# A change to a kernel

A Trainium2 kernel in Tile. Each change is traced through the code before it is run; then its result is given, and at the end why.

## The inputs

From the reference program:

~~~python
D_MODEL = 1024
BATCH = 1
SEQ = 512
DEPTH = 2
HEAD_DIM = 64
A_HEADS = 4
B_HEADS = 6
C_Q_HEADS = 6
C_KV_HEADS = 2
C_GROUP = C_Q_HEADS // C_KV_HEADS
A_W = A_HEADS * HEAD_DIM
B_W = B_HEADS * HEAD_DIM
C_W = C_Q_HEADS * HEAD_DIM
C_KV_W = C_KV_HEADS * HEAD_DIM
Q_BLOCK = 128
BAND_BLOCK = 128
SWA_WINDOW = 128
DILATED_PATTERNS = ((128, 1), (512, 4), (2048, 16))
ROPE_THETA = 10000.0
RMS_EPS = 1e-6
SPLIT_SIZES = (A_W, A_W, A_W, A_HEADS, A_W,
               B_W, B_W, B_W, B_W,
               C_W, C_KV_W, C_KV_W, C_W,
               D_MODEL, D_MODEL, D_MODEL)
IN_COLS = sum(SPLIT_SIZES)
kernel_name = "hybrid_fox_dilated_swa_gated_block"
_drawn_inputs = setup_inputs
def setup_inputs(seed: int = 0) -> dict:
    key = jax.random.key(seed)
    ks = jax.random.split(key, 10)
    f32 = jnp.float32
    x = jax.random.normal(ks[0], (BATCH, SEQ, D_MODEL), f32)
    norm_g = 1.0 + 0.05 * jax.random.normal(ks[1], (DEPTH, D_MODEL), f32)
    w_in = jax.random.normal(ks[2], (DEPTH, D_MODEL, IN_COLS), f32) * D_MODEL ** -0.5
    b_forget = 2.5 + 0.5 * jax.random.normal(ks[3], (DEPTH, A_HEADS), f32)
    sinks = 0.5 * jax.random.normal(ks[4], (DEPTH, C_Q_HEADS), f32)
    w_br_a = jax.random.normal(ks[5], (DEPTH, A_W, D_MODEL), f32) * A_W ** -0.5
    w_br_b = jax.random.normal(ks[6], (DEPTH, B_W, D_MODEL), f32) * B_W ** -0.5
    w_br_c = jax.random.normal(ks[7], (DEPTH, C_W, D_MODEL), f32) * C_W ** -0.5
    w_out = jax.random.normal(ks[8], (DEPTH, D_MODEL, D_MODEL), f32) * D_MODEL ** -0.5
    final_norm_g = 1.0 + 0.05 * jax.random.normal(ks[9], (D_MODEL,), f32)
    return {"x": x, "norm_g": norm_g, "w_in": w_in, "b_forget": b_forget, "sinks": sinks,
            "w_br_a": w_br_a, "w_br_b": w_br_b, "w_br_c": w_br_c, "w_out": w_out,
            "final_norm_g": final_norm_g}
def setup_inputs(seed=0):
    import zlib
    import numpy as np
    out = dict(_drawn_inputs(seed))
    spreads = {}
    factors = {'norm_g': 2.834, 'sinks': 8.0}
    for name, (base, spread) in spreads.items():
        noise = np.random.default_rng([zlib.crc32(name.encode()), seed]).standard_normal(out[name].shape)
        drawn = base * np.exp(spread * noise) if base else spread * noise
        out[name] = __import__('jax').numpy.asarray(drawn.astype(out[name].dtype))
    for name, factor in factors.items():
        out[name] = (out[name] * factor).astype(out[name].dtype)
    return out
~~~

## The kernel

This version passes the check below.

~~~python
from contextlib import ExitStack
import concourse.bass as bass
import concourse.tile as tile
from concourse import mybir
from concourse._compat import with_exitstack
F32 = mybir.dt.float32
F32R = mybir.dt.float32r
I32 = mybir.dt.int32
AF = mybir.ActivationFunctionType
ALU = mybir.AluOpType
P = 128
S = 512
D = 1024
L = 2
KT = 8
HD = 64
EPS = 1e-6
BIG = 1e30
COL = dict(qa=0, ka=256, va=512, fa=768, za=772, qb=1028, kb=1412, vb=1796, zb=2180,
           qc=2564, kc=2948, vc=3076, zc=3204, ga=3588, gb=4612, gc=5636)
NBR = (2, 3, 3)
CH = 520
RING = 6
def _chunks():
    out = []
    for l in range(L):
        for k in range(KT):
            out.append((("v", l, k), 512))
        for j in range(4):
            out.append((("f", l, j), 520))
        cols = []
        for n, w in (("qa", 2), ("ka", 2), ("za", 2), ("qb", 3), ("kb", 3), ("zb", 3),
                     ("qc", 3), ("kc", 1), ("zc", 3), ("ga", 8), ("gb", 8), ("gc", 8)):
            cols += [COL[n] + P * i for i in range(w)]
        for c in cols:
            for h in range(2):
                out.append((("u", l, c, h), 512))
        for br in range(3):
            for i in range(8):
                out.append((("p", l, br, i), P * NBR[br]))
        for e in range(8):
            for h in range(2):
                out.append((("o", l, e, h), 512))
    return out
def _offsets():
    off, at = {}, 0
    for key, n in _chunks():
        off[key] = (at, n)
        at += P * n
    return off, at
@with_exitstack
def tile_trunk(ctx: ExitStack, tc: tile.TileContext, xT, wpk, gT, gfT, bfg, snk,
               mask_a, mask_b, mask_c, ident_d, upper_d, cos_d, sin_d, out):
    nc = tc.nc
    off, _ = _offsets()
    sb = ctx.enter_context(tc.tile_pool(name="sb", bufs=1))
    pp = ctx.enter_context(tc.tile_pool(name="pp", bufs=1, space=bass.MemoryType.PSUM))
    ctx.enter_context(tc.manual_schedule())
    uid = [0]
    def T(shape, dt, tag, bufs=1):
        uid[0] += 1
        return sb.tile(shape, dt, tag=tag, name=f"{tag}_{uid[0]}", bufs=bufs)
    def PS(tag, bufs):
        uid[0] += 1
        return pp.tile([P, S], F32, tag=tag, name=f"{tag}_{uid[0]}", bufs=bufs)
    def mm_bank():
        return PS("mm", 3)
    def att_bank():
        return PS("att", 4)
    def pv_bank():
        return PS("pv", 1)
    def tmp():
        return T([P, S], F32, "tmp", 7)
    def rd(ap):
        return ap.bitcast(F32)
    def const(src, shape, tag):
        t = T(shape, F32, tag)
        nc.sync.dma_start(t, src)
        return t
    g_sb = T([P, L, KT], F32, "g")
    nc.scalar.dma_start(g_sb, gT)
    x1d = tc.dram_tile([P, KT, S], F32, name="x1d")
    ones = T([P, 1], F32, "ones")
    nc.vector.memset(ones, 1.0)
    items = []
    def step(pe, chunks=()):
        items.append((list(chunks), pe))
    def do(*fns):
        for fn in fns:
            if fn is not None:
                items.append((None, fn))
    def mm3(ps, wh, wl, xh, xl, first, last):
        nc.tensor.matmul(ps, wh, xh, start=first, stop=False)
        nc.tensor.matmul(ps, wh, xl, start=False, stop=False)
        nc.tensor.matmul(ps, wl, xh, start=False, stop=last)
    def unit(l, col):
        return [("u", l, col, h) for h in range(2)]
    def run_unit(HL, xh, xl):
        ps = mm_bank()
        for k in range(KT):
            wh, wl = HL[k // 4]
            c = (k % 4) * P
            mm3(ps, wh[:, c:c + P], wl[:, c:c + P], xh[k], xl[k], k == 0, k == KT - 1)
        return ps
    XH, XL = [None] * KT, [None] * KT
    st = {}
    def split_x(x, l, k, parts=1):
        XH[k] = T([P, S], F32R, f"xh{k}")
        XL[k] = T([P, S], F32R, f"xl{k}")
        g = g_sb[:, l, k:k + 1]
        w = S // parts
        for c in range(0, S, w):
            c = slice(c, c + w)
            nc.scalar.activation(XH[k][:, c], x[:, c], AF.Copy, scale=g)
        for c in range(0, S, w):
            c = slice(c, c + w)
            nc.vector.scalar_tensor_tensor(XL[k][:, c], x[:, c], g, rd(XH[k][:, c]),
                                           op0=ALU.mult, op1=ALU.subtract)
    def square_sum(x, k):
        if k == 0:
            st["acc"] = T([P, S], F32, "ys", 2)
            nc.scalar.activation(st["acc"], x, AF.Square)
        else:
            sq = tmp()
            nc.scalar.activation(sq, x, AF.Square)
            eng = nc.vector if k == KT - 1 else nc.gpsimd
            eng.tensor_tensor(st["acc"], st["acc"], sq, op=ALU.add)
    def rms_pe(_, tbs=range(4), acc="acc"):
        ps = st["ss"] = pv_bank()
        for n, tb in enumerate(tbs):
            nc.tensor.matmul(ps[:, tb:tb + 1], st[acc][:, n * P:(n + 1) * P], ones,
                             start=True, stop=True)
    def rms_post(tbs=range(4)):
        c = slice(tbs[0], tbs[-1] + 1)
        v, t, vh = (T([P, 4], F32, n)[:, c] for n in ("rv", "rt", "rh"))
        seed = T([P, 4], I32, "r0")[:, c]
        st["r"] = T([P, 4], F32, "r")
        r = st["r"][:, c]
        nc.vector.tensor_scalar(v, st["ss"][:, c], 1.0 / D, EPS, op0=ALU.mult, op1=ALU.add)
        nc.vector.tensor_scalar(seed, v.bitcast(I32), -0.5, float(0x5F3759DF), op0=ALU.mult, op1=ALU.add)
        nc.vector.tensor_scalar(vh, v, -0.5, None, op0=ALU.mult)
        y = seed.bitcast(F32)
        for _ in range(3):
            nc.vector.tensor_tensor(t, y, y, op=ALU.mult)
            nc.vector.tensor_tensor(t, t, vh, op=ALU.mult)
            nc.vector.scalar_tensor_tensor(r, t, 1.5, y, op0=ALU.add, op1=ALU.mult)
            y = r
    def rbc_pe(_, tbs=range(4)):
        ps = st["rb"] = pv_bank()
        for n, tb in enumerate(tbs):
            nc.tensor.transpose(ps[:, n * P:(n + 1) * P],
                                st["r"][:, tb:tb + 1].to_broadcast([P, P]), st["ident"])
    def rbc_post():
        rbc = st["rbc"] = T([P, S], F32, "rbc")
        nc.scalar.copy(rbc, st["rb"])
    def v_item(l, k):
        def pe(HL):
            if k == 0:
                st["vb"] = [att_bank() for _ in range(4)]
            wh, wl = HL[0]
            for tb in range(4):
                xh, xl = XH[k][:, tb * P:(tb + 1) * P], XL[k][:, tb * P:(tb + 1) * P]
                ps = st["vb"][tb]
                nc.tensor.matmul(ps, xh, wh[:, :S], start=k == 0, stop=False)
                nc.tensor.matmul(ps, xh, wl[:, :S], start=False, stop=False)
                nc.tensor.matmul(ps, xl, wh[:, :S], start=False, stop=k == KT - 1)
        step(pe, [("v", l, k)])
    def vbc_evac():
        st["VB"] = []
        for tb in range(4):
            t = T([P, 8, P], F32R, f"vb{tb}")
            ps = st["vb"][tb].rearrange("p (h d) -> p h d", h=8)
            r = st["r"][:, tb:tb + 1]
            nc.scalar.activation(t[:, :, :HD], ps, AF.Copy, scale=r)
            nc.vector.scalar_tensor_tensor(t[:, :, HD:], ps, r, rd(t[:, :, :HD]),
                                           op0=ALU.mult, op1=ALU.subtract)
            st["VB"].append(t)
    def va_item(l):
        W = 260
        def one(HL, tb, ps):
            n = 0
            for j in range(4):
                wh, wl = HL[j]
                for kk in range(2):
                    k = 2 * j + kk
                    xh, xl = XH[k][:, tb * P:(tb + 1) * P], XL[k][:, tb * P:(tb + 1) * P]
                    w = slice(kk * W, (kk + 1) * W)
                    nc.tensor.matmul(ps[:, :W], xh, wh[:, w], start=k == 0, stop=False)
                    nc.tensor.matmul(ps[:, :W], xh, wl[:, w], start=False, stop=False)
                    nc.tensor.matmul(ps[:, :W], xl, wh[:, w], start=False, stop=k == KT - 1)
        def pe(HL):
            st["va"] = []
            for tb in range(4):
                ps = att_bank() if tb == 3 else mm_bank()
                one(HL, tb, ps)
                st["va"].append(ps)
        def post():
            st["VA"] = []
            f = st["f"] = T([P, 4, 4], F32, "f")
            for tb in range(4):
                t = T([P, 4, P], F32R, f"va{tb}")
                ps = st["va"][tb]
                p3 = ps[:, :256].rearrange("p (h d) -> p h d", h=4)
                r = st["r"][:, tb:tb + 1]
                nc.vector.scalar_tensor_tensor(f[:, tb, :], ps[:, 256:260], r,
                                               st["bf"][:, 4 * l:4 * l + 4],
                                               op0=ALU.mult, op1=ALU.add)
                nc.scalar.activation(t[:, :, :HD], p3, AF.Copy, scale=r)
                nc.vector.scalar_tensor_tensor(t[:, :, HD:], p3, r, rd(t[:, :, :HD]),
                                               op0=ALU.mult, op1=ALU.subtract)
                st["VA"].append(t)
            e = T([P, 4, 4], F32, "fe")
            nc.scalar.activation(e, f, AF.Abs)
            nc.scalar.activation(e, e, AF.Exp, scale=-1.0)
            nc.scalar.activation(e, e, AF.Ln, bias=1.0)
            lf = st["lf"] = T([P, 4, 4], F32, "lf")
            nc.vector.scalar_tensor_tensor(lf, f, 0.0, e, op0=ALU.min, op1=ALU.subtract)
        return pe, post, [("f", l, j) for j in range(4)]
    def cum_pe(_):
        ps = st["cu"] = pv_bank()
        lf = st["lf"]
        o3 = ps[:, 0:16].rearrange("p (b h) -> p b h", b=4)
        nc.tensor.matmul(ps[:, 0:16], st["upper"], lf.rearrange("p b h -> p (b h)"),
                         start=True, stop=False)
        ob = ones.to_broadcast([P, P])
        for b in range(3):
            n = 3 - b
            nc.tensor.matmul(o3[:, b + 1:4, :], ob, lf[:, b:b + 1, :].to_broadcast([P, n, 4]),
                             start=False, stop=b == 2)
    def cum_post():
        c8 = T([P, 16], F32, "c8")
        ch = T([P, 16], F32R, "ch")
        cc = st["cc"] = T([P, 16, 2], F32, "cc")
        nc.vector.tensor_scalar(c8, st["cu"][:, 0:16], -8.0, None, op0=ALU.mult)
        nc.vector.tensor_copy(ch, c8)
        nc.vector.tensor_copy(cc[:, :, 0], rd(ch))
        nc.vector.tensor_tensor(cc[:, :, 1], c8, rd(ch), op=ALU.subtract)
    def crow_prep(p):
        cb = st["cb"] = T([P, 4, P], F32, "tmp", 7)
        cc = st["cc"].rearrange("p (b h) t -> p b h t", b=4)
        c4 = cb.rearrange("p b (w r) -> p b w r", w=4)
        for n, h in ((0, 2 * p + 1), (2, 2 * p)):
            nc.vector.tensor_copy(c4[:, :, n:n + 2, :],
                                  cc[:, :, h, :].unsqueeze(3).to_broadcast([P, 4, 2, 32]))
    def crow_item(p):
        def pe(_):
            ps = st["cr"] = mm_bank()
            for tb in range(4):
                nc.tensor.transpose(ps[:, tb * P:(tb + 1) * P], st["cb"][:, tb, :], st["ident"])
        def post():
            ps = st["cr"]
            nc.scalar.copy(st["K2", 2 * p][HD:, :], ps[HD:, :])
            nc.scalar.copy(st["K2", 2 * p + 1][:HD, :], ps[:HD, :])
        return pe, post
    def qk_tile():
        return T([P, S], F32R, "qk", 12)
    def plain(ps):
        t = tmp()
        nc.vector.tensor_tensor(t, ps, st["rbc"], op=ALU.mult)
        return t
    def rope_1(ps):
        t, sw = plain(ps), tmp()
        for a, b in ((0, 32), (32, 0), (64, 96), (96, 64)):
            nc.sync.dma_start(sw[a:a + 32, :], t[b:b + 32, :])
        return t, sw
    def rope_2(t, sw):
        nc.gpsimd.tensor_tensor(sw, sw, st["sin"], op=ALU.mult)
        nc.vector.tensor_tensor(t, t, st["cos"], op=ALU.mult)
        nc.vector.tensor_tensor(t, t, sw, op=ALU.add)
    def q_fill(t, h, aug):
        for o in range(2):
            a, b = slice(HD * o, HD * o + HD), slice(HD - HD * o, 2 * HD - HD * o)
            q = st["QS", h + o] = qk_tile()
            if aug:
                q2 = st["Q2", h + o] = qk_tile()
                nc.gpsimd.memset(rd(q2[b, :]), 1.0 / 32)
            nc.scalar.copy(q[a, :], t[a, :])
            nc.vector.tensor_tensor(q[b, :], t[a, :], rd(q[a, :]), op=ALU.subtract)
            if aug:
                nc.scalar.copy(q2[a, :], t[a, :])
    def k_fill(t, h, aug):
        for o in range(2):
            a, b = slice(HD * o, HD * o + HD), slice(HD - HD * o, 2 * HD - HD * o)
            kh = st["KH", h + o] = qk_tile()
            k2 = st["K2", h + o] = qk_tile()
            nc.scalar.copy(kh[a, :], t[a, :])
            nc.vector.tensor_tensor(k2[a, :], t[a, :], rd(kh[a, :]), op=ALU.subtract)
            nc.scalar.copy(kh[b, :], t[a, :])
            if not aug:
                nc.gpsimd.tensor_tensor(k2[b, :], t[a, :], rd(kh[a, :]), op=ALU.subtract)
    def qk_item(l, kind, n, h):
        rope = kind[1] != "a"
        fill = q_fill if kind[0] == "q" else k_fill
        d = {}
        def pe(HL):
            d["ps"] = run_unit(HL, XH, XL)
        def p1():
            if rope:
                d["t"], d["sw"] = rope_1(d["ps"])
            else:
                d["t"] = plain(d["ps"])
        def p2():
            fill(d["t"], h, True)
        def p3():
            rope_2(d["t"], d["sw"])
            fill(d["t"], h, False)
        return unit(l, COL[kind] + P * n), pe, p1, None if rope else p2, p3 if rope else None
    def z_item(l, kind, n, pair):
        d = {}
        def pe(HL):
            d["ps"] = run_unit(HL, XH, XL)
        def p1():
            zr = d["zr"] = tmp()
            nc.vector.scalar_tensor_tensor(zr, d["ps"], 0.25, st["rbc"], op0=ALU.mult, op1=ALU.mult)
            sz = st["sz", pair] = T([P, S], F32, "sz", 2)
            nc.scalar.activation(sz, zr, AF.Tanh, scale=2.0)
        def p2():
            sz = st["sz", pair]
            nc.vector.scalar_tensor_tensor(sz, sz, 1.0, d["zr"], op0=ALU.add, op1=ALU.mult)
        return unit(l, COL[kind] + P * n), pe, p1, p2, None
    NSB = (2, 2, 3, 4)
    def s_item(l, h):
        d = {}
        band = h >= 10
        def pe(_):
            q = st["QS", h]
            q2 = st["Q2", h] if h < 4 else q
            kv = h if not band else 100 + (h - 10) // 3
            kh, k2 = st["KH", kv], st["K2", kv]
            d["ps"] = []
            def blk(ps, i, a, n):
                qs = slice(i * P, (i + 1) * P)
                nc.tensor.matmul(ps, q[:, qs], kh[:, a:a + n], start=True, stop=False)
                nc.tensor.matmul(ps, q2[:, qs], k2[:, a:a + n], start=False, stop=True)
            if band:
                for b in range(2):
                    bank = att_bank()
                    for j in range(2):
                        i = 2 * b + j
                        blk(bank[:, j * 256:(j + 1) * 256], i, max(0, i - 1) * P, 256)
                    d["ps"] += [bank[:, 0:P] if b == 0 else bank[:, 0:256], bank[:, 256:512]]
            else:
                bank = att_bank()
                blk(bank[:, 0:256], 0, 0, 256)
                blk(bank[:, 256:512], 1, 0, 256)
                d["ps"] += [bank[:, 0:P], bank[:, 256:512]]
                for i, n in ((2, 384), (3, 512)):
                    bank = att_bank()
                    blk(bank[:, :n], i, 0, n)
                    d["ps"].append(bank[:, :n])
        def post():
            pt = st["P"] = T([P, 1280], F32, "P")
            ng = T([P, 4], F32, "ng", 2)
            den = T([P, 4], F32, "den", 2)
            at = 0
            blks = []
            for i in range(4):
                n = d["ps"][i].shape[-1]
                if band:
                    m = st["mc"][:, 256 - n:256]
                    init = st["nsnk"][:, l * 6 + h - 10:l * 6 + h - 9]
                else:
                    m = st["ma" if h < 4 else "mb"][:, 384 - P * i:512]
                    init = 3.0e38
                pb = pt[:, at:at + n]
                nc.vector.tensor_tensor_reduce(pb, d["ps"][i], m, -0.125, init, ALU.add, ALU.min,
                                               accum_out=ng[:, i:i + 1])
                nc.scalar.activation(pb, pb, AF.Exp, bias=ng[:, i:i + 1], scale=-1.0,
                                     accum_out=den[:, i:i + 1])
                blks.append(pb)
                at += n
            es = None
            if band:
                es = T([P, 4], F32, "es", 2)
                nc.scalar.activation(es, ng, AF.Exp, bias=st["snk"][:, l * 6 + h - 10:l * 6 + h - 9])
            d["x"] = (den, es, blks)
        def scale():
            den, es, blks = d["x"]
            if True:
                if band:
                    nc.vector.tensor_tensor(den, den, es, op=ALU.add)
                nc.vector.reciprocal(den, den)
                for i in range(4):
                    nc.vector.tensor_scalar(blks[i], blks[i], den[:, i:i + 1], None, op0=ALU.mult)
        return pe, post, scale
    def t_item(h):
        d = {}
        band = h >= 10
        def pe(_):
            pt = st["P"]
            def tr(ps, c, src):
                nc.tensor.transpose(ps[:, c * P:(c + 1) * P], pt[:, src * P:(src + 1) * P], st["ident"])
            if band:
                b0, b1 = att_bank(), att_bank()
                diag = lambda i: 0 if i == 0 else 2 * i
                prev = lambda i: 2 * i - 1
                for c, s in enumerate((diag(3), diag(1), prev(2))):
                    tr(b0, c, s)
                for c, s in enumerate((diag(2), prev(3), diag(0), prev(1))):
                    tr(b1, c, s)
                d["bk"] = [(b0, 384, 128), (b1, 512, 512)]
            else:
                at = (0, 1, 3, 6)
                b0, b1, b2 = att_bank(), att_bank(), att_bank()
                for i in range(4):
                    tr(b0, i, at[i])
                tr(b1, 0, at[3] + 3)
                for i in range(1, 4):
                    tr(b1, i, at[i] + 1)
                for i in range(2, 4):
                    tr(b2, i - 2, at[i] + 2)
                d["bk"] = [(b0, 512, 896), (b1, 512, 128), (b2, 256, 640)]
        def post():
            for bk, n, o in d["bk"]:
                hh = st["PH"][:, o:o + n]
                nc.scalar.copy(hh, bk[:, :n])
                nc.vector.tensor_tensor(st["PL"][:, o:o + n], bk[:, :n], rd(hh), op=ALU.subtract)
        return pe, post
    def pv_item(l, h, pair):
        d = {}
        band = h >= 10
        def pe(_):
            ps = d["ps"] = pv_bank()
            if h < 4:
                v = [st["VA"][j][:, h, :] for j in range(4)]
            else:
                n = h - 4 if not band else 6 + (h - 10) // 3
                v = [st["VB"][j][:, n, :] for j in range(4)]
            if band:
                plan = ((0, 768, 0, 256), (2, 512, 256, 256), (1, 256, 128, 256), (3, 0, 256, 256))
            else:
                plan = ((0, 896, 0, 512), (1, 256, 128, 384), (2, 640, 256, 256), (3, 0, 256, 256))
            for w, src in enumerate((st["PH"], st["PL"])):
                for m, (j, o, q, n) in enumerate(plan):
                    nc.tensor.matmul(ps[:, q:q + n], v[j], src[:, o:o + n],
                                     start=w == 0 and m == 0, stop=w == 1 and m == 3)
        o = h % 2
        def copy():
            yl = d["yl"] = tmp()
            nc.scalar.copy(yl[:HD, :], d["ps"][HD:, :])
        def plus():
            if o == 0:
                st["ys"] = T([P, S], F32, "ys", 2)
            nc.vector.tensor_tensor(st["ys"][HD * o:HD * o + HD, :], d["ps"][:HD, :], d["yl"][:HD, :], op=ALU.add)
        def rest():
            ys = st["ys"]
            nc.vector.tensor_tensor(ys, ys, st["sz", pair], op=ALU.mult)
            yh = T([P, S], F32R, "y", 12)
            yo = T([P, S], F32R, "y", 12)
            nc.scalar.copy(yh, ys)
            nc.vector.tensor_tensor(yo, ys, rd(yh), op=ALU.subtract)
            st["Y", pair] = (yh, yo)
        return pe, copy, plus, rest if o else None
    def m_item(l, br, i):
        base = (0, 2, 5)[br]
        d = {}
        def pe(HL):
            d["g"] = run_unit(HL, XH, XL)
            ps = d["p"] = mm_bank()
            wh, wl = HL[2]
            n = NBR[br]
            for kk in range(n):
                yh, yo = st["Y", base + kk]
                mm3(ps, wh[:, kk * P:(kk + 1) * P], wl[:, kk * P:(kk + 1) * P], yh, yo,
                    kk == 0, kk == n - 1)
        def p1():
            gr = d["gr"] = tmp()
            nc.vector.tensor_tensor(gr, d["g"], st["rbc"], op=ALU.mult)
            nc.scalar.activation(gr, gr, AF.Tanh, scale=0.5)
        def p2():
            gr = d["gr"]
            if br == 0:
                m = st["M", i] = T([P, S], F32, "mg", 8)
                nc.vector.scalar_tensor_tensor(m, gr, 1.0, d["p"], op0=ALU.add, op1=ALU.mult)
                return
            m = st["M", i]
            nc.vector.scalar_tensor_tensor(gr, gr, 1.0, d["p"], op0=ALU.add, op1=ALU.mult)
            if br == 1:
                nc.gpsimd.tensor_tensor(m, m, gr, op=ALU.add)
                return
            nc.vector.tensor_tensor(m, m, gr, op=ALU.add)
            pair = []
            for w in range(2):
                n = 2 * i + w
                pair.append(T([P, S], F32R, "qk", 12) if n < 12 else T([P, S], F32R, "y", 12))
            nc.scalar.copy(pair[0], m)
            nc.vector.tensor_tensor(pair[1], m, rd(pair[0]), op=ALU.subtract)
            st["MH", i], st["ML", i] = pair
        return unit(l, COL["g" + "abc"[br]] + P * i) + [("p", l, br, i)], pe, p1, p2, None
    def load_res(e):
        t = st["xr", e] = T([P, S], F32, "sz", 2)
        nc.sync.dma_start(t, xT[:, e, :])
    def o_item(e):
        d = {}
        def pe(HL):
            if e == 0:
                load_res(0)
                load_res(1)
            d["ps"] = run_unit(HL, [st["MH", i] for i in range(8)], [st["ML", i] for i in range(8)])
        def post():
            x1 = tmp()
            nc.vector.tensor_tensor(x1, d["ps"], st["xr", e], op=ALU.add)
            if e + 2 < 8:
                load_res(e + 2)
            nc.sync.dma_start(x1d[:, e, :], x1)
            split_x(x1, 1, e)
            square_sum(x1, e)
        step(pe, [("o", 0, e, h) for h in range(2)])
        do(post)
    HT = S // 2
    def load_half(n):
        hf, e = divmod(n, 8)
        t = st["xr", n] = T([P, S], F32, "sz", 2)[:, :HT]
        nc.sync.dma_start(t, x1d[:, e, hf * HT:(hf + 1) * HT])
    def last_item(hf, e):
        d = {}
        n = 8 * hf + e
        tok = slice(hf * HT, (hf + 1) * HT)
        def pe(HL):
            if n == 0:
                load_half(0)
                load_half(1)
            if hf == 0:
                st["WO", e] = HL
            ps = mm_bank()[:, :HT]
            for k in range(KT):
                wh, wl = st["WO", e][k // 4]
                c = (k % 4) * P
                mm3(ps, wh[:, c:c + P], wl[:, c:c + P], st["MH", k][:, tok], st["ML", k][:, tok],
                    k == 0, k == KT - 1)
            d["ps"] = ps
        def post():
            if hf == 0:
                st["X2", e] = T([P, S], F32, "mg", 8)
            x2 = st["X2", e][:, tok]
            nc.vector.tensor_tensor(x2, d["ps"], st["xr", n], op=ALU.add)
            if n + 2 < 16:
                load_half(n + 2)
            acc = f"acc{hf}"
            if e == 0:
                st[acc] = T([P, S], F32, "ys", 2)[:, :HT]
                nc.scalar.activation(st[acc], x2, AF.Square)
            else:
                sq = tmp()[:, :HT]
                nc.scalar.activation(sq, x2, AF.Square)
                nc.vector.tensor_tensor(st[acc], st[acc], sq, op=ALU.add)
            nc.scalar.activation(x2, x2, AF.Copy, scale=st["gf"][:, e:e + 1])
        step(pe, [("o", L - 1, e, h) for h in range(2)] if hf == 0 else ())
        do(post)
    def store_half(hf):
        rbc = T([P, S], F32, "rbc")[:, :HT]
        nc.scalar.copy(rbc, st["rb"][:, :HT])
        for g in range(4):
            o = tmp()
            for j in range(2):
                e = 2 * g + j
                x2 = st["X2", e][:, hf * HT:(hf + 1) * HT]
                ot = o[:, j * HT:(j + 1) * HT]
                if e in (5, 7):
                    nc.gpsimd.tensor_tensor(ot, x2, rbc, op=ALU.mult)
                else:
                    nc.vector.tensor_tensor(ot, st["rb"][:, :HT], x2, op=ALU.mult)
            nc.sync.dma_start(out[:, hf, 2 * g:2 * g + 2, :], o.rearrange("p (e t) -> p e t", e=2))
    def last_projection():
        h0, h1 = range(0, 2), range(2, 4)
        for e in range(8):
            last_item(0, e)
        for e in range(8):
            last_item(1, e)
            if e == 1:
                step(lambda _: rms_pe(_, h0, "acc0"))
                do(lambda: rms_post(h0))
            if e == 3:
                step(lambda _: rbc_pe(_, h0))
                do(lambda: store_half(0))
        step(lambda _: rms_pe(_, h1, "acc1"))
        do(lambda: rms_post(h1))
        step(lambda _: rbc_pe(_, h1))
        do(lambda: store_half(1))
    xs = [T([P, S], F32, "mg", 8) for _ in range(KT)]
    def solo(item):
        ch, pe, p1, p2, p3 = item
        step(pe, ch)
        do(p1, p2, p3)
    def layer(l):
        if l == 0:
            for k in range(KT):
                v_item(0, k)
        pe, post, ch = va_item(l)
        step(rms_pe)
        do(rms_post, vbc_evac)
        step(pe, ch)
        do(post)
        step(rbc_pe)
        do(rbc_post)
        def K(kind, n, h):
            return qk_item(l, kind, n, h)
        def Z(kind, n, pair):
            return z_item(l, kind, n, pair)
        def M(br, i):
            return m_item(l, br, i)
        qa = K("qa", 0, 0)
        step(qa[1], qa[0])
        step(cum_pe)
        do(cum_post, lambda: crow_prep(0), qa[2], qa[3])
        solo(K("ka", 0, 0))
        cr = crow_item(0)
        step(cr[0])
        do(cr[1])
        solo(Z("za", 0, 0))
        plan = {
            "b0": [("qa", 1, 2)],
            "a1": [("za", 1, 1)],
            "b1": [("ka", 1, 2)],
            "a2": [("qb", 0, 4)],
            "b2": [("kb", 0, 4)],
            "a3": [("zb", 0, 2)],
            "b3": [("qb", 1, 6)],
            "a4": [("kb", 1, 6)],
            "b4": [("zb", 1, 3)],
            "a5": [(0, 0)],
            "b5": [("qb", 2, 8)],
            "a6": [("kb", 2, 8)],
            "b6": [(0, 1)],
            "a7": [(0, 2)],
            "b7": [("kc", 0, 100)],
            "a8": [(0, 3)],
            "b8": [("qc", 0, 10)],
            "a9": [("zb", 2, 4)],
            "b9": [("qc", 1, 12), ("zc", 0, 5)],
            "a10": [(0, 4)],
            "b10": [("qc", 2, 14)],
            "a11": [(0, 5)],
            "b11": [(0, 6)],
            "a12": [(0, 7)],
            "b12": [(1, 0)],
            "a13": [("zc", 1, 6)],
            "b13": [(1, 1)],
            "a14": [(1, 2)],
            "b14": [("zc", 2, 7)],
            "a15": [(1, 3)],
            "b15": [(1, 4)],
            "a16": [(1, 5)],
            "b16": [(1, 6), (1, 7)],
        }
        def items_of(slot):
            out = []
            for p in plan[slot]:
                if len(p) == 2:
                    out.append(M(*p))
                else:
                    out.append((Z if p[0][0] == "z" else K)(*p))
            return out
        a3, b_prev = [], []
        for h in range(17):
            A = items_of(f"a{h}") if h else []
            B = items_of(f"b{h}")
            if h:
                tpe, tpost = t_item(h - 1)
                vpe, vcopy, vplus, vrest = pv_item(l, h - 1, (h - 1) // 2)
                step(tpe)
                do(*[it[2] for it in b_prev])
                do(tpost)
                do(*[it[3] for it in b_prev])
                do(*a3)
                if h == 2:
                    do(cr[1])
                for it in A:
                    step(it[1], it[0])
                step(vpe)
            if h < 16:
                spe, spost, sscale = s_item(l, h)
                step(spe)
            do(*[it[2] for it in A])
            if h < 16:
                do(spost)
            if h:
                do(vcopy)
            if h < 16:
                do(sscale)
            if h:
                do(vplus)
            do(*[it[3] for it in A])
            if h:
                do(vrest)
            do(*[it[4] for it in b_prev])
            a3 = [it[4] for it in A]
            if h == 1:
                do(lambda: crow_prep(1))
            if h < 16:
                for n, it in enumerate(B):
                    step(it[1], it[0])
                    if n + 1 < len(B):
                        do(it[2], it[3])
                        it = B[n] = it[:2] + (None, None) + it[4:]
                b_prev = B
                if h == 1:
                    cr = crow_item(1)
                    step(cr[0])
            else:
                for it in B:
                    solo(it)
        for i in range(8):
            solo(M(2, i))
        if l + 1 < L:
            o_item(0)
            for e in range(1, 8):
                o_item(e)
                v_item(1, e - 1)
            v_item(1, 7)
        else:
            last_projection()
    for l in range(L):
        layer(l)
    seq = [c for it in items for c in it[0] or ()]
    raw, hl = {}, {}
    ptr = dict(dma=0, split=0)
    def dma_to(n):
        while ptr["dma"] < min(n, len(seq)):
            i = ptr["dma"]
            o, w = off[seq[i]]
            t = raw[i] = T([P, CH], F32, "raw", RING)
            nc.sync.dma_start(t[:, :w], bass.AP(tensor=wpk.tensor, offset=wpk.offset + o,
                                                ap=[[w, P], [1, w]]))
            ptr["dma"] += 1
    def places(key):
        n = 2 * key[2] + key[3] if key[:2] == ("o", L - 1) else 0
        if n < RING:
            return T([P, CH], F32R, "wh", RING), T([P, CH], F32R, "wl", RING)
        if n < 10:
            t = T([P, 2 * S], F32R, f"vb{n - 6}")
            return t[:, :S], t[:, S:]
        if n < 12:
            return T([P, S], F32R, f"va{2 * n - 20}"), T([P, S], F32R, f"va{2 * n - 19}")
        return T([P, S], F32R, f"xh{n - 12}"), T([P, S], F32R, f"xl{n - 12}")
    def split_to(n):
        while ptr["split"] < min(n, len(seq)):
            i = ptr["split"]
            w = off[seq[i]][1]
            h, lo = places(seq[i])
            r = raw.pop(i)
            (nc.vector.tensor_copy if i == 0 else nc.scalar.copy)(h[:, :w], r[:, :w])
            eng = nc.vector if i < KT else nc.gpsimd
            eng.tensor_tensor(lo[:, :w], r[:, :w], rd(h[:, :w]), op=ALU.subtract)
            hl[i] = (h, lo)
            ptr["split"] += 1
    warm = T([P, 1], F32, "warm")
    nc.scalar.activation(warm, ones, AF.Exp)
    cold = T([P, S], F32R, "qk", 12)
    nc.vector.memset(rd(cold), 0.0)
    ps = pv_bank()
    for _ in range(9):
        nc.tensor.matmul(ps, cold[:, :P], cold, start=True, stop=True)
    for k in range(KT):
        nc.sync.dma_start(xs[k], xT[:, k, :])
        dma_to(min(k + 1, RING))
    split_x(xs[0], 0, 0, 2)
    split_to(1)
    split_x(xs[1], 0, 1)
    split_to(2)
    square_sum(xs[0], 0)
    nsnk = st["nsnk"] = T([P, 6 * L], F32, "nsnk")
    st["PH"] = T([P, 1408], F32R, "PH")
    st["PL"] = T([P, 1408], F32R, "PL")
    def load_consts():
        st["ident"] = const(ident_d, [P, P], "ident")
        st["cos"] = const(cos_d, [P, S], "cos")
        st["sin"] = const(sin_d, [P, S], "sin")
        st["upper"] = const(upper_d, [P, P], "upper")
        st["bf"] = const(bass.AP(tensor=bfg.tensor, offset=bfg.offset, ap=[[0, P], [1, 4 * L]]), [P, 4 * L], "bf")
        st["snk"] = const(bass.AP(tensor=snk.tensor, offset=snk.offset, ap=[[0, P], [1, 6 * L]]), [P, 6 * L], "snk")
        st["ma"] = const(mask_a, [P, S], "ma")
        st["mb"] = const(mask_b, [P, S], "mb")
        st["mc"] = const(mask_c, [P, 256], "mc")
        st["gf"] = const(gfT, [P, KT], "gf")
    pos = 0
    for n, (chunks, fn) in enumerate(items):
        if chunks is None:
            fn()
            continue
        split_to(pos + len(chunks))
        dma_to(ptr["split"] + RING)
        fn([hl.pop(i) for i in range(pos, pos + len(chunks))])
        if n < KT - 1:
            if n + 2 < KT:
                split_x(xs[n + 2], 0, n + 2)
            square_sum(xs[n + 1], n + 1)
        if n == 4:
            load_consts()
            nc.vector.tensor_scalar(nsnk, st["snk"], -1.0, None, op0=ALU.mult)
            nc.gpsimd.memset(rd(st["PH"][:, :P]), 0.0)
            nc.gpsimd.memset(rd(st["PL"][:, :P]), 0.0)
        split_to(pos + RING)
        dma_to(ptr["split"] + RING - 2)
        pos += len(chunks)
def _consts():
    import numpy as np
    q = np.arange(P)[:, None]
    dist = 384 + q - np.arange(S)[None, :]
    f = np.float32
    ma = np.where(dist >= 0, 0.0, -BIG).astype(f)
    mult = (dist <= 128).astype(np.int64) + (dist % 4 == 0) + (dist % 16 == 0)
    mb = np.where((dist >= 0) & (mult > 0), 8.0 * np.log(np.maximum(mult, 1)), -BIG).astype(f)
    dc = 128 + q - np.arange(256)[None, :]
    mc = np.where((dc >= 0) & (dc <= 127), 0.0, -BIG).astype(f)
    inv = (10000.0 ** (-np.arange(0, HD, 2) / HD)).astype(f)
    ang = inv[:, None] * np.arange(S, dtype=f)[None, :]
    c, s = np.cos(ang), np.sin(ang)
    cos = np.concatenate([c, c, c, c]).astype(f)
    sin = np.concatenate([-s, s, -s, s]).astype(f)
    return dict(mask_a=ma, mask_b=mb, mask_c=mc, ident=np.eye(P, dtype=f),
                upper=np.triu(np.ones((P, P), f)), cos=cos, sin=sin)
def _pack(w_in, w_br, w_out):
    import numpy as np
    off, total = _offsets()
    flat = np.empty(total, w_in.dtype)
    def block(a):
        n, c = a.shape[0] // P, a.shape[1]
        return a.reshape(n, P, c).transpose(1, 0, 2).reshape(-1)
    for key, (o, n) in off.items():
        kind, l = key[:2]
        if kind == "v":
            r = slice(P * key[2], P * key[2] + P)
            a = np.concatenate([w_in[l, r, COL["vb"]:COL["vb"] + 384], w_in[l, r, COL["vc"]:COL["vc"] + 128]], 1)
        elif kind == "f":
            a = w_in[l, 256 * key[2]:256 * key[2] + 256, COL["va"]:COL["va"] + 260]
        elif kind == "u":
            a = w_in[l, 512 * key[3]:512 * key[3] + 512, key[2]:key[2] + P]
        elif kind == "p":
            a = w_br[key[2]][l, :, P * key[3]:P * key[3] + P]
        else:
            a = w_out[l, 512 * key[3]:512 * key[3] + 512, P * key[2]:P * key[2] + P]
        flat[o:o + P * n] = block(a)
    return flat
def kernel(x, norm_g, w_in, b_forget, sinks, w_br_a, w_br_b, w_br_c, w_out, final_norm_g):
    import numpy as _np
    import concourse.bacc as _bacc
    import concourse.tile as _tile
    from concourse.bass_utils import run_bass_kernel_spmd as _run
    x, norm_g, w_in, b_forget, sinks, w_br_a, w_br_b, w_br_c, w_out, final_norm_g = (
        _np.asarray(a) for a in (x, norm_g, w_in, b_forget, sinks, w_br_a, w_br_b, w_br_c, w_out, final_norm_g))
    arrays = dict(
        xT=x[0].T.reshape(KT, P, S).transpose(1, 0, 2),
        wpk=_pack(w_in, (w_br_a, w_br_b, w_br_c), w_out),
        gT=norm_g.reshape(L, KT, P).transpose(2, 0, 1),
        gfT=final_norm_g.reshape(KT, P).T,
        bfg=b_forget.reshape(-1),
        snk=sinks.reshape(-1),
    )
    arrays.update(_consts())
    nc = _bacc.Bacc("TRN2", target_bir_lowering=False, num_devices=1)
    feed, args = {}, []
    for name, a in arrays.items():
        a = _np.ascontiguousarray(a)
        feed[f"in_{name}_dram"] = a
        args.append(nc.dram_tensor(f"in_{name}_dram", a.shape, mybir.dt.from_np(a.dtype), kind="ExternalInput").ap())
    args.append(nc.dram_tensor("out_0_dram", (P, 2, KT, S // 2), F32, kind="ExternalOutput").ap())
    with _tile.TileContext(nc) as tc:
        tile_trunk(tc, *args)
    r = _run(nc, [feed], core_ids=[0])
    o = r.results[0]["out_0_dram"]
    return o.transpose(1, 3, 2, 0).reshape(1, S, D)
~~~

## The check

Each version is built for the chip and then run in the instruction-level simulator with its race detector on. The run must end, and the outputs must be finite and agree with the reference within bounds. A version can fail by a data race, a semaphore race, a deadlock, NaN or inf, wrong values, a read of memory that it has not written, or a refusal by the build. The simulator fills memory that was never written with NaN and refuses most reads of bytes that still belong to an earlier tile. Tile gives a tile its slot at its first write; tiles of one tag take their slots in the order in which the code first writes them, while other ready work may be reordered; a deadlock over slots is found when the kernel is built.

## Change 1, to the kernel above

~~~diff
--- before.py
+++ after.py
@@ -70,7 +70,7 @@
     def pv_bank():
         return PS("pv", 1)
     def tmp():
-        return T([P, S], F32, "tmp", 7)
+        return T([P, S], F32, "tmp", 9)
     def rd(ap):
         return ap.bitcast(F32)
     def const(src, shape, tag):
@@ -236,7 +236,7 @@
         nc.vector.tensor_copy(cc[:, :, 0], rd(ch))
         nc.vector.tensor_tensor(cc[:, :, 1], c8, rd(ch), op=ALU.subtract)
     def crow_prep(p):
-        cb = st["cb"] = T([P, 4, P], F32, "tmp", 7)
+        cb = st["cb"] = T([P, 4, P], F32, "tmp", 9)
         cc = st["cc"].rearrange("p (b h) t -> p b h t", b=4)
         c4 = cb.rearrange("p b (w r) -> p b w r", w=4)
         for n, h in ((0, 2 * p + 1), (2, 2 * p)):
@@ -259,13 +259,13 @@
         nc.vector.tensor_tensor(t, ps, st["rbc"], op=ALU.mult)
         return t
     def rope_1(ps):
-        t, sw = plain(ps), tmp()
+        x, sw, t = plain(ps), tmp(), tmp()
         for a, b in ((0, 32), (32, 0), (64, 96), (96, 64)):
-            nc.sync.dma_start(sw[a:a + 32, :], t[b:b + 32, :])
+            nc.sync.dma_start(sw[a:a + 32, :], x[b:b + 32, :])
+        nc.gpsimd.tensor_tensor(t, x, st["cos"], op=ALU.mult)
         return t, sw
     def rope_2(t, sw):
-        nc.gpsimd.tensor_tensor(sw, sw, st["sin"], op=ALU.mult)
-        nc.vector.tensor_tensor(t, t, st["cos"], op=ALU.mult)
+        nc.vector.tensor_tensor(sw, sw, st["sin"], op=ALU.mult)
         nc.vector.tensor_tensor(t, t, sw, op=ALU.add)
     def q_fill(t, h, aug):
         for o in range(2):
@@ -445,8 +445,8 @@
         def rest():
             ys = st["ys"]
             nc.vector.tensor_tensor(ys, ys, st["sz", pair], op=ALU.mult)
-            yh = T([P, S], F32R, "y", 12)
-            yo = T([P, S], F32R, "y", 12)
+            yh = T([P, S], F32R, "y", 10)
+            yo = T([P, S], F32R, "y", 10)
             nc.scalar.copy(yh, ys)
             nc.vector.tensor_tensor(yo, ys, rd(yh), op=ALU.subtract)
             st["Y", pair] = (yh, yo)
@@ -482,7 +482,7 @@
             pair = []
             for w in range(2):
                 n = 2 * i + w
-                pair.append(T([P, S], F32R, "qk", 12) if n < 12 else T([P, S], F32R, "y", 12))
+                pair.append(T([P, S], F32R, "qk", 12) if n < 12 else T([P, S], F32R, "y", 10))
             nc.scalar.copy(pair[0], m)
             nc.vector.tensor_tensor(pair[1], m, rd(pair[0]), op=ALU.subtract)
             st["MH", i], st["ML", i] = pair
@@ -633,15 +633,15 @@
             "a11": [(0, 5)],
             "b11": [(0, 6)],
             "a12": [(0, 7)],
-            "b12": [(1, 0)],
+            "b12": [(1, 0), (1, 1)],
             "a13": [("zc", 1, 6)],
-            "b13": [(1, 1)],
-            "a14": [(1, 2)],
+            "b13": [(1, 2), (1, 3)],
+            "a14": [(1, 4)],
             "b14": [("zc", 2, 7)],
-            "a15": [(1, 3)],
-            "b15": [(1, 4)],
-            "a16": [(1, 5)],
-            "b16": [(1, 6), (1, 7)],
+            "a15": [(1, 5)],
+            "b15": [(1, 6)],
+            "a16": [(1, 7)],
+            "b16": [],
         }
         def items_of(slot):
             out = []
@@ -651,7 +651,7 @@
                 else:
                     out.append((Z if p[0][0] == "z" else K)(*p))
             return out
-        a3, b_prev = [], []
+        a3, b3, b_prev, v_prev = [], [], [], None
         for h in range(17):
             A = items_of(f"a{h}") if h else []
             B = items_of(f"b{h}")
@@ -659,15 +659,18 @@
                 tpe, tpost = t_item(h - 1)
                 vpe, vcopy, vplus, vrest = pv_item(l, h - 1, (h - 1) // 2)
                 step(tpe)
-                do(*[it[2] for it in b_prev])
                 do(tpost)
-                do(*[it[3] for it in b_prev])
-                do(*a3)
+                for it in b_prev:
+                    do(it[2], it[3])
+                do(v_prev)
                 if h == 2:
                     do(cr[1])
+                do(*a3)
+                do(*b3)
                 for it in A:
                     step(it[1], it[0])
                 step(vpe)
+                v_prev = vrest
             if h < 16:
                 spe, spost, sscale = s_item(l, h)
                 step(spe)
@@ -681,10 +684,10 @@
             if h:
                 do(vplus)
             do(*[it[3] for it in A])
-            if h:
+            if h == 16:
                 do(vrest)
-            do(*[it[4] for it in b_prev])
             a3 = [it[4] for it in A]
+            b3 = [it[4] for it in b_prev]
             if h == 1:
                 do(lambda: crow_prep(1))
             if h < 16:
~~~

### Trace

1. Hunks in diff order.
 - `tmp()` and `crow_prep`: tag "tmp" goes from 7 to 9 slots of 2 KiB.
 - `rope_1`/`rope_2`: a third tmp, `t`, is added. GpSimd does `x*cos`, and VectorE now does `sw*sin`.
 - `rest` and `m_item`: tag "y" goes from 12 to 10 slots.
 - `plan`: M(1,1..7) moves earlier, and "b16" is empty.
 - Head loop: `do(tpost)` comes before the B evacuations. p1 and p2 run per item. `vrest` is deferred one trip through `v_prev`. The B items' p3 is deferred through `b3`.

2. Space: tmp adds 2 x 2048 = 4096 B and y removes 2 x 2048 = 4096 B per partition. The net is zero.

3. Rope operands. `x` comes from `plain`, a VectorE read of PSUM into SBUF. The four DMAs fill all 128 rows of `sw`. `nc.gpsimd.tensor_tensor(t, x, st["cos"], ...)` has only SBUF operands; the Trainium skill's PSUM page bars GpSimd from PSUM alone. `rope_2` then adds `t` and `sw`, both written. The result is the same rotation. Closed.

4. Are tmp slots enough with p3 deferred? At the top of trip h+2 an old B rope can hold `t`, `sw`, and an A rope can hold `t`, `sw`. A new B rope then takes `x`, `sw`, `t`, which makes 7. `yl` and `zr` are released inside their own stretch of a trip. Nine slots cover it.

5. Do deferred fills arrive before their S matmul?
 - kb for head 4 is in "b2": p1 runs at h=3, `b3` runs early in h=4, and `step(spe)` for 4 follows.
 - qc for 10 is in "b8": p1 at h=9, p3 early in h=10, before S(10).
 - kc (100) in "b7" fills at h=9.
 - qc 12 in "b9" has p1 inline at h=9 and p3 at h=11; qc 14 fills at h=12.
 - ka 2 in "b1" is not a rope item, so its p2 runs at h=2, ahead of `cr[1]`, which then writes the other halves of K2.
 All names exist in time. Later fills only ease the "qk" tag.

6. "y" with 10 slots: pairs 0..4 fill it.
 - Pair 5 (heads 10, 11) has its rest early in h=13 and reuses pair 0. The last reader is M(0,7) in "a12", already issued.
 - Pair 6 reuses pair 1 at h=15.
 - Pair 7 has its rest at the end of h=16 and reuses pair 2, last read by M(1,7) in "a16", whose `step(it[1], it[0])` comes earlier in that trip.
 - M(2,6) and M(2,7) reuse pairs 3 and 4, read only by branch 1.
 This closes, and explains the plan hunk.

7. Y producers: M(0,0) in "a5" reads pair 1. Pair 1's rest comes through `do(v_prev)` at h=5, before the A steps. M(1,0) in "b12" reads pairs 2 to 4; pair 4's rest is at h=11. M(2,0) runs after h=16. Closed.

8. `st["ys"]` under the deferred rest: `rest` reads it at the top of the next trip. The even head's `plus` rebinds it later in that trip. The right tile is used.

9. `st["sz", pair]` is also read by the deferred rest, and tag "sz" keeps 2 slots. Pair n+2 needs the slot of pair n, so in written order each Z item's p1 and p2 must not both be issued ahead of rest(n).
 - Pair 2, "a3": `do(v_prev)` at h=3 issues rest(0), and A's p1 comes later in the same trip. Good.
 - Pair 3, "b4": PE runs at h=4. p1 and p2 run at h=5 in `for it in b_prev: do(it[2], it[3])`. The next line is `do(v_prev)`, and at h=5 `v_prev` is the vrest of h=4, which is head 3, pair 1.
 So p1 of pair 3 comes before rest(1).

10. Slots at that moment: one "sz" slot holds pair 1, the other holds pair 2 (written at h=3, rest at h=7). Pair 3's first write is `nc.scalar.activation(sz, zr, AF.Tanh, scale=2.0)`. It needs pair 1 released, and pair 1 is released after `nc.vector.tensor_tensor(ys, ys, st["sz", pair], op=ALU.mult)` in rest(1). Between the two on VectorE stands p2, `scalar_tensor_tensor(sz, sz, 1.0, d["zr"], ...)`, which reads the Tanh's output. In written order the chain is: Tanh waits for rest(1), rest(1) stands behind p2 on VectorE, and p2 waits for Tanh. That is a cycle. The Trainium skill's page on TensorE gives VectorE a strict FIFO queue, so the engine cannot step past p2.

11. Was the old order free of this? There rest(1) ran at the end of h=4, ahead of Z(3)'s p1 at h=5. The cycle is new.

12. Can reordering dissolve it? rest(1)'s multiply depends on neither Tanh nor p2, so a scheduler free to hoist it would escape. The kernel enters `tc.manual_schedule()`, whose name says that the written order is the schedule. The body of that mode is not printed, so this stays the one open point. The kernel's close placing of loads and evacuations fits a mode that keeps code order.

13. The other "sz" turns:
 - pair 4 (p1 at h=9) needs rest(2), at h=7;
 - pair 5 (p1 at h=10) needs rest(3), at h=9;
 - pair 6 (h=13) needs rest(4), at h=11;
 - pair 7 (h=15) needs rest(5), at h=13.
 All are in order. Only pair 3 fails, in layer 0 already.

14. mm banks, 3 slots: each M takes 2. In "b12" and "b13" the first M is evacuated inline before the second. The B evacuations come before the A steps. No shortage.

15. Weighing: the values, the space and the "y" and "tmp" counts hold. The one fault is the "sz" slot at h=5, where the writer of pair 3 is put ahead of the last reader of pair 1. With the written order kept, the expected result is a slot deadlock reported at build time. Only a hoist of rest(1) would save it.

Verdict before the run: it deadlocks (chance of passing: 21 in 100).

### Result

The version deadlocked.

~~~text
DeadlockException: Deadlock detected!
Tile raw_350_1538 (needed by I-1539, InstDMACopy from kernel.py::726) is waiting for a slot of tag 'raw' of pool 'sb' (bufs=6); all of that tag's slots are held by raw_301_1308, raw_302_1310, raw_309_1354, raw_310_1356, raw_339_1481, raw_340_1483.
Tile sz_330_1451 (needed by I-1452, InstActivation from kernel.py::316) is waiting for a slot of tag 'sz' of pool 'sb' (bufs=2); all of that tag's slots are held by sz_210_887, sz_280_1210.
If the tiles on a line above must be live at the same time, raise bufs= for their tag or give some of them another tag.
  line 861, in kernel: with _tile.TileContext(nc) as tc:
~~~

## Trying a fix

Steps 9 and 10 found it. In the message's sz line, sz_330_1451 is pair 3, wanted by Tanh I-1452; sz_210_887 and sz_280_1210 are pairs 1 and 2. The raw line is likely fallout. Running v_prev before the b_prev loop puts rest(1) first, without a third slot.

~~~diff
--- before.py
+++ after.py
@@ -661,7 +661,7 @@
                 step(tpe)
                 do(tpost)
+                do(v_prev)
                 for it in b_prev:
                     do(it[2], it[3])
-                do(v_prev)
                 if h == 2:
                     do(cr[1])
~~~

At h=5 rest(1) now precedes pair 3's Tanh, so its slot has been released; the remaining sz turns are ordered too. The rest also takes its two y tiles before the B evacuations, but the readers of the reused slots were issued in earlier trips. At most seven tmp tiles plus short-lived ones fit nine, and space is unchanged. The residual risk is a second fault after h=5, which the early stop could have hidden. Chance of passing: 88 in 100.

The patched version passed the check.

The run confirms that the reordered `do(v_prev)` breaks the cycle: the build finishes and the outputs agree, though the patched version was not run on a chip. The patch cures the fault and adds no third slot. It gives up having the B evacuations ahead of the deferred `rest`; the deferral by a trip stays. The old place, `do(vrest)` at the end of the trip, would also keep the order.

## Why change 1 failed

The rule is that a slot is freed only after the last use of its tile, so the first write of the tile that reuses the slot waits for the last read of the old tile. With written order kept, the build deadlocks when that last read itself stands behind an instruction that needs that first write. It comes from the printed slot rule, the code and the message. In the earlier passing kernel `do(vrest)` at the end of h=4 protected these lines.

On a chip. The build stops while the instructions are being ordered, so no program exists and nothing reaches a chip.

The trace in hindsight. Steps 9 and 10 decided it.

Step 4 holds: its 7 is a bound for three ropes live at once, which no trip of this plan reaches, `zr` and `yl` are taken and released within one trip as it says, and the patched version keeps nine slots.

Step 12 left the behaviour of `tc.manual_schedule()` open, its body not printed; the deadlock settles that `rest(1)` was not hoisted. Step 13's later turns are in order, and the patched version bears this out.

To carry over. When a consumer is moved later, check for every tag it reads whether its last read now comes after the write that reuses the slot. If it does, look for an instruction ahead of that read on the same engine that needs that write, directly or through others: with the order kept, that is a deadlock.
